# A change to a kernel

A Trainium2 kernel in Tile. Each change is traced through the code before it is run; then its result is given, and at the end why.

## The inputs

From the reference program:

~~~python
D_MODEL = 1024
BATCH = 1
SEQ = 256
DEPTH = 2
GRID_W = 64
CTX_LEN = 256
N_MIXERS = 2
N_A = (DEPTH + 1) // 2
N_B = DEPTH // 2
MLA_HEADS = 8
QK_NOPE = 128
QK_ROPE = 64
V_DIM = 128
QK_DIM = QK_NOPE + QK_ROPE
Q_LORA = 384
KV_LORA = 256
ROPE_THETA = 10000.0
Q_BLOCK = 128
GM_CHUNK = 128
GM_GROUPS = 8
GM_HALF = 2 * D_MODEL
GM_GROUP_DIM = GM_HALF // GM_GROUPS
FFN_HIDDEN = 4 * D_MODEL
N_MOD = 6
EPS = 1e-6
REL_BUCKETS = 32
REL_MAX_EXACT = 16
REL_MAX_DIST = 128
ATTN_HEADS = 8
GLA_HEADS = 4
GLA_DK = 64
GLA_DV = 128
GLA_RANK = 16
GLA_TAU = 16.0
GLA_CHUNK = 64
SWA_HEADS = ATTN_HEADS
SWA_KV_HEADS = 2
SWA_DH = 64
SWA_WINDOW = 128
MOBA_HEADS = ATTN_HEADS
MOBA_KV_HEADS = 2
MOBA_DH = 128
MOBA_BLOCK = 256
MOBA_TOPK = 3
MOBA_Q_CHUNK = 32
A_WIDTH = GLA_HEADS * GLA_DV
B_WIDTH = SWA_HEADS * SWA_DH
C_WIDTH = MOBA_HEADS * MOBA_DH
EVEN_WIDTH = A_WIDTH + B_WIDTH
EVEN_COLS = 2832
ODD_SPLITS = (C_WIDTH, MOBA_KV_HEADS * MOBA_DH, MOBA_KV_HEADS * MOBA_DH, C_WIDTH)
def setup_inputs(seed=0):
    out = dict(first_inputs(seed))
    for name, value in second_inputs(seed + 1).items():
        if name != "x":
            out[name + "_2"] = value
    return out
def setup_inputs(seed=0):
    import zlib
    import numpy as np
    out = dict(_drawn_inputs(seed))
    spreads = {}
    factors = {'ctx': 2.887,
     'norm_mix_g': 2.79,
     'mla_q_a_norm': 8.0,
     'mla_kv_a_norm': 8.0,
     'mla_q_norm': 8.0,
     'mla_k_norm': 8.0,
     'gm_ln_g': 4.91,
     'gm_ln_b': 8.0,
     'gm_bs': 4.926,
     'norm_gain_2': 3.822,
     'final_gain_2': 2.902,
     'rel_bias_2': 3.108,
     'gla_b_up_2': 3.451,
     'gla_norm_gain_2': 8.0,
     'swa_sinks_2': 8.0}
    for name, (base, spread) in spreads.items():
        noise = np.random.default_rng([zlib.crc32(name.encode()), seed]).standard_normal(out[name].shape)
        drawn = base * np.exp(spread * noise) if base else spread * noise
        out[name] = __import__('jax').numpy.asarray(drawn.astype(out[name].dtype))
    for name, factor in factors.items():
        out[name] = (out[name] * factor).astype(out[name].dtype)
    return out
~~~

## The kernel

This version passes the check below. Parts that the changes do not touch are left out, as marked.

~~~python
import math
from contextlib import ExitStack
import numpy as np
import concourse.bass as bass
import concourse.tile as tile
from concourse import mybir
from concourse._compat import with_exitstack
from concourse.masks import make_identity
F32 = mybir.dt.float32
F32R = mybir.dt.float32r
I32 = mybir.dt.int32
BF16 = mybir.dt.bfloat16
AF = mybir.ActivationFunctionType
ALU = mybir.AluOpType
AX = mybir.AxisListType
PSUM = bass.MemoryType.PSUM
DRAM = bass.MemoryType.DRAM
P = 128
D = 1024
S = 256
EPS = 1e-6
SLOT = 1024
# ... lines 23 to 28 stand in the diff
        self.items = []
        self.n_dma = 0
        self.n_prep = 0
# ... lines 32 to 35 left out
        self.limit = 1 << 30
# ... lines 37 to 41 left out
    def raw_item(self, ap, a, b, fn):
        self.items.append(("a", ap, a, b, fn))
# ... lines 44 to 48 left out
        t = self.raw.tile([P, SLOT], F32, name="raw", tag="raw")
# ... lines 50 to 61 left out
            hi = self.hi.tile([P, SLOT], F32R, name="whi", tag="whi")
# ... lines 63 to 72 left out
    def start(self):
        while self.n_dma < min(len(self.items), N_RAW):
            self._dma()
    def upto(self, i):
        while self.n_prep <= min(i, len(self.items) - 1):
            self._prep()
    def get(self, held=0):
        w = self.n_get
        self.n_get += 1
        i = self.order[w]
        first = self.order[w - held]
        last = min(w + AHEAD, len(self.order) - 1, w - held + N_SPLIT - 1)
        self.upto(i)
        self.upto(min(self.order[last], self.limit))
        return self.parts.pop(i)
@with_exitstack
def fused_kernel(ctx: ExitStack, tc: tile.TileContext, a, out):
    nc = tc.nc
    pe, act, dve, pool = nc.tensor, nc.scalar, nc.vector, nc.gpsimd
    const = ctx.enter_context(tc.tile_pool(name="const", bufs=1))
    keep = ctx.enter_context(tc.tile_pool(name="keep", bufs=1))
    rawp = ctx.enter_context(tc.tile_pool(name="rawp", bufs=N_RAW))
# ... lines 95 to 102 stand in the diff
        return accp.tile([P, 512], F32, name="acc", tag="acc")
    def wk():
        return wkp.tile([P, 512], F32, name="wk", tag="wk")
    def small(n, name, dt=F32):
        return sm.tile([P, n], dt, name=name, tag=name)
    def mm(o, l, r, start, stop_):
        pe.matmul(o, l, r, start=start, stop=stop_)
    def mm3(o, l, r, start, stop_):
        mm(o, l[0], r[0], start, False)
        mm(o, l[0], r[1], False, False)
        mm(o, l[1], r[0], False, stop_)
    def split(src, hi, lo):
        act.activation(out=hi, in_=src, func=AF.Copy)
        dve.tensor_tensor(out=lo, in0=src, in1=hi.bitcast(F32), op=ALU.subtract)
    def stt(o, i0, sc, i1, op0, op1, **kw):
        dve.scalar_tensor_tensor(out=o, in0=i0, scalar=sc, in1=i1, op0=op0, op1=op1, **kw)
    def tt(o, i0, i1, op):
        dve.tensor_tensor(out=o, in0=i0, in1=i1, op=op)
    def ts(o, i, s1, s2, op0, op1):
        dve.tensor_scalar(out=o, in0=i, scalar1=s1, scalar2=s2, op0=op0, op1=op1)
    def ts1(o, i, s1, op0):
# ... lines 124 to 158 stand in the diff
            ("mla_kv_a_norm", 2), ("gm_ln_g", 16), ("mla_q_norm", 1), ("mla_k_norm", 1)]]
    col = {}
    with tc.tile_pool(name="vecp", bufs=1) as vecp:
        for i, group in enumerate(VEC):
# ... lines 163 to 165 left out
            for nm, cnt in group:
                src = a[nm]
                if nm in ("mla_q_norm", "mla_k_norm"):
                    src = src[:, 0:P]
                elif len(src.shape) == 2:
                    src = src.rearrange("l (k p) -> (l k) p", p=P)
                else:
                    src = src.rearrange("(k p) -> k p", p=P)
# ... lines 174 to 180 left out
            for nm, cnt in group:
                col[nm] = c[:, r:r + cnt]
                r += cnt
    ada_b = [col["ada_b"][:, i * 48:(i + 1) * 48] for i in range(2)]
    gmix = [col["norm_mix_g"][:, i * 8:(i + 1) * 8] for i in range(2)]
    gffn = [col["norm_ffn_g"][:, i * 8:(i + 1) * 8] for i in range(2)]
    g2 = [col["norm_gain_2"][:, i * 8:(i + 1) * 8] for i in range(2)]
    qag, kvag = col["mla_q_a_norm"], col["mla_kv_a_norm"]
    st = Stream(nc, rawp, hip, lop)
# ... lines 190 to 242 stand in the diff
                st.upto(st.n_prep)
# ... lines 244 to 253 stand in the diff
        n, done = len(weights), 0
        for i, w in enumerate(weights):
            while done < len(e) and done * n <= i * len(e):
                st.items.append(e[done])
                done += 1
            st.weight(*w)
        for x in e[done:]:
# ... lines 261 to 278 stand in the diff
    add(w_ + grid(a["gm_w_in"][0], D, 0, 2048), [(1, 2), (1, 3)])
    add(grid(a["gm_w_out"][0], 2048, 0, D), [(1, 4)])
    add(grid(a["ffn_w1"][1], D, 0, 4096), [(1, 5)])
    add(grid(a["ffn_w2"][1], 4096, 0, D))
    we, wd = a["w_in_even_2"][0], a["w_in_odd_2"][0]
    EV_NAT = [(512, 352), (864, 352), (1216, 336)]
    add([(cols(we, k, 2, c0, cn), 2, cn) for c0, cn in EV_NAT for k in range(0, 8, 2)])
    add(grid(we, D, 256, 512) + grid(we, D, 2064, 2320) + grid(we, D, 2320, 2832) + grid(we, D, 0, 256)
        + grid(we, D, 1552, 2064))
# ... lines 288 to 290 left out
    def finish_tile(k, ps, g, nstat):
        xk = xT[:, k, :]
        if g is not None:
            stt(xk, ps, g[:, k:k + 1], xk, ALU.mult, ALU.add)
        else:
            tt(xk, xk, ps, ALU.add)
        sq = sm.tile([P, S], F32, name="sqx", tag="sqx")
        act.activation(out=sq, in_=xk, func=AF.Square)
        mm(nstat[:, 0:S], ones, sq, k == 0, k == 7)
    def new_stat():
        return stp.tile([P, 512], F32, name="stat", tag="stat")
    def out_proj(kt, rhs, finish):
        for j in range(4):
            y = [acc(), acc()]
            for b in range(kt // 4):
                w = st.get()
                for i in range(2):
                    c = slice(i * P, (i + 1) * P)
                    for k in range(4):
                        kk = b * 4 + k
                        mm3(y[i][:, 0:S], (w[0][:, k, c], w[1][:, k, c]), rhs(kk), kk == 0, kk == kt - 1)
            for i in range(2):
                finish(2 * j + i, y[i][:, 0:S])
    def modulated(stat, scale, shift, hT):
        rb = sm.tile([P, S], F32, name="rstd", tag="rstd", bufs=1)
        rsqrt(rb, stat[:, 0:S], S, 1.0 / D)
        for k in range(8):
            t = sm.tile([P, S], F32, name="modt", tag="modt")
            hi, lo = hT[0][:, k, :], hT[1][:, k, :]
            stt(t, xT[:, k, :], scale[:, k:k + 1], rb, ALU.mult, ALU.mult)
            act.activation(out=hi, in_=t, func=AF.Identity, bias=shift[:, k:k + 1])
            stt(lo, t, shift[:, k:k + 1], hi.bitcast(F32), ALU.add, ALU.subtract)
    def transposed_pair(rhs):
        ws = [st.get(), st.get(1)]
        o = wk()
        for i in range(2):
            c = slice(i * P, (i + 1) * P)
            for k in range(8):
                w = ws[k // 4]
# ... lines 330 to 359 stand in the diff
            ropek = [m0.tile([P, 2, 64], F32, name=f"ropek{i}") for i in range(2)]
            pool.dma_start(out=cosn, in_=a["cos"].rearrange("(t p) d -> p t d", p=P))
# ... lines 362 to 389 stand in the diff
                    sv = sinn[:, t, :].rearrange("p (g h e) -> p g h e", g=2, h=2)
                    gv = g.rearrange("p (g h e) -> p g h e", g=2, h=2)
# ... lines 392 to 439 stand in the diff
                for t in range(2):
                    for k in range(2):
                        kk = k2 * 2 + k
                        tok = slice(t * P, (t + 1) * P)
                        mm3(qa[t][:, 0:384], (hx[0][:, kk, tok], hx[1][:, kk, tok]),
                            (w[0][:, k, :], w[1][:, k, :]), kk == 0, kk == 7)
            for k in range(2):
# ... lines 447 to 578 stand in the diff
            h, t = units[u]
            o = wk()
            for j in range(4):
                pe.transpose(o[:, j * P:(j + 1) * P], e[:, j * P:(j + 1) * P], ident)
            if t == 0:
                PT[h] = m2p.tile([P, 4, S], F32, name="pT", tag="pT")
# ... lines 585 to 626 stand in the diff
    def ffn(i, stat):
        hT = new_hT()
        ada_need(i, 3, 4)
        modulated(stat, mod[i, 4], mod[i, 3], hT)
        with ExitStack() as es:
            fp = es.enter_context(tc.tile_pool(name=f"ffn{i}", bufs=2))
            f1 = es.enter_context(tc.tile_pool(name=f"ffnh{i}", bufs=1))
            hid = [f1.tile([P, 32, S], F32R, name=f"hid{j}") for j in range(2)]
            for g in range(16):
# ... lines 636 to 638 left out
                hh = hid[0][:, 2 * g:2 * g + 2].rearrange("p h t -> p (h t)")
# ... lines 640 to 648 left out
    stat = ffn(0, stat)
# ... lines 650 to 652 left out
    with ExitStack() as es:
        gp = es.enter_context(tc.tile_pool(name="gp", bufs=2))
# ... lines 655 to 723 left out
        stat = new_stat()
        out_proj(16, lambda k: (ug[0][:, k], ug[1][:, k]), lambda k, ps: finish_tile(k, ps, mod[1, 2], stat))
    NB = 384
# ... lines 727 to 729 left out
    with tc.tile_pool(name="brp", bufs=1) as brp:
        rel = brp.tile([33, 8], F32, name="rel")
        tab = brp.tile([33, 2 * NB], F32, name="tab")
# ... lines 733 to 744 left out
        for c0, off in ((0, NB), (P, P), (2 * P, 0)):
# ... lines 746 to 752 left out
    stat = ffn(1, stat)
# ... lines 754 to 762 left out
    def head_softmax(o, h, own_first, scale, pool_, sink=None):
# ... lines 764 to 767 left out
        nm = small(2, "nm2")
# ... lines 769 to 787 left out
        for j, src in enumerate((2, 1, 0) if own_first else (2, 0, 1)):
            pe.transpose(o[:, j * P:(j + 1) * P], s[:, src * P:(src + 1) * P], ident)
        pt = pool_.tile([P, NB], F32, name="hpt", tag="hpt", bufs=3)
# ... lines 791 to 798 left out
            t = sm.tile([P, S], F32, name="modt", tag="modt")
# ... lines 800 to 803 left out
        rb = pool_.tile([P, S], F32, name="rb")
# ... lines 805 to 813 left out
    with ExitStack() as es:
        ep = es.enter_context(tc.tile_pool(name="ep", bufs=1))
        e2 = es.enter_context(tc.tile_pool(name="e2", bufs=2))
# ... lines 817 to 832 left out
        rb, rc, rs = row_factors(stat, ep, 0.125)
# ... lines 834 to 856 left out
        kn = ep.tile([P, 2, 256], F32, name="knat")
# ... lines 858 to 862 left out
        for i in range(2):
# ... lines 864 to 866 left out
            act.activation(out=g, in_=g, func=AF.Silu)
        adT = ep.tile([32, S], F32, name="adT")
        pool.memset(adT, 1.0)
        o = wk()
        for t in range(2):
            pe.transpose(o[0:16, t * P:(t + 1) * P], adn[:, t, :], ident)
        act.activation(out=adT[0:16, :], in_=o[0:16, 0:S], func=AF.Copy)
        z = wk()
        for t in range(2):
# ... lines 876 to 882 stand in the diff
        stt(laf, z, 0.0, z2, ALU.min, ALU.subtract)
        bT = wk()
        for dt_ in range(2):
            for t in range(2):
                mm(bT[:, dt_ * S + t * P:dt_ * S + (t + 1) * P], la[:, t, dt_ * P:(dt_ + 1) * P], U, True, True)
        dif = wk()
        for t in range(2):
            mm(dif[:, t * 256:(t + 1) * 256], V, la[:, t, :], True, True)
        eb = ep.tile([P, 2, S], F32, name="eb")
# ... lines 892 to 899 stand in the diff
        tt(ebr, eb, rb2, ALU.mult)
        tt(kdf, kdf, kn.rearrange("p t d -> p (t d)"), ALU.mult)
        kT = wk()
        for dt_ in range(2):
            for t in range(2):
# ... lines 905 to 911 stand in the diff
        bkT = ep.tile([P, 2, S], F32, name="bkT")
        for t in range(2):
            kv2 = kbv[:, t, 0:128].rearrange("p (g d) -> p g d", g=2)
            for i in range(2):
                pool.tensor_copy(out=kdup[:, t, :, i * 64:(i + 1) * 64], in_=kv2)
        o = wk()
        for g in range(2):
            for t in range(2):
                pe.transpose(o[:, g * S + t * P:g * S + (t + 1) * P], kdup[:, t, g, :], ident)
# ... lines 921 to 996 left out
        sc = {0: swa_s(0), 1: swa_s(1)}
# ... lines 998 to 1013 left out
                tmp = sm.tile([P, S], F32, name="modt", tag="modt")
                tt(tmp, ops[:, 0:S], bgT[:, h // 2, :], ALU.mult)
                split(tmp, cT[0][:, 4 + h // 2], cT[1][:, 4 + h // 2])
        stat = new_stat()
        out_proj(8, lambda k: (cT[0][:, k], cT[1][:, k]), lambda k, ps: finish_tile(k, ps, None, stat))
    with ExitStack() as es:
        op_ = es.enter_context(tc.tile_pool(name="op", bufs=1))
        o2 = es.enter_context(tc.tile_pool(name="o2", bufs=2))
        hT = gained(g2[1])
        rb, rc, rs = row_factors(stat, op_, 128.0 ** -0.5)
# ... lines 1024 to 1048 left out
        sc = {0: mo_s(0), 1: mo_s(1)}
# ... lines 1050 to 1059 left out
            tmp = sm.tile([P, S], F32, name="modt", tag="modt")
# ... lines 1061 to 1069 left out
            xg = sm.tile([P, S], F32, name="modt", tag="modt")
# ... lines 1071 to 1073 left out
                    xn[t][k // 4] = wk() if k else stp.tile([P, 512], F32, name="stat", tag="stat") if t else wk()
# ... lines 1075 to 1094 left out
    inv = (10000.0 ** (-np.arange(0, 32, 2, dtype=f) / f(32))).astype(f)
# ... lines 1096 to 1102 left out
    tab = np.zeros((33, 768), f)
# ... lines 1104 to 1107 left out
    same = s // 64 == t // 64
# ... lines 1109 to 1132 left out
~~~

## The check

Each version is built for the chip and then run in the instruction-level simulator with its race detector on. The run must end, and the outputs must be finite and agree with the reference within bounds. A version can fail by a data race, a semaphore race, a deadlock, NaN or inf, wrong values, a read of memory that it has not written, or a refusal by the build. The simulator fills memory that was never written with NaN and refuses most reads of bytes that still belong to an earlier tile. Tile gives a tile its slot at its first write; tiles of one tag take their slots in the order in which the code first writes them, while other ready work may be reordered; a deadlock over slots is found when the kernel is built.

## Change 1, to the kernel above

~~~diff
--- before.py
+++ after.py
@@ -23,6 +23,8 @@
 N_RAW = 5
 N_SPLIT = 6
 AHEAD = 3
+RS_MAGIC = -551520641.0
+RS_A, RS_B, RS_C, RS_M = -2.668206250168118, 3.2009214969751634, -6.9879606582847655, 0.14064561923549743
 class Stream:
     def __init__(self, nc, raw, hi, lo):
         self.nc, self.raw, self.hi, self.lo = nc, raw, hi, lo
@@ -95,8 +97,8 @@
     hip = ctx.enter_context(tc.tile_pool(name="hip", bufs=N_SPLIT))
     lop = ctx.enter_context(tc.tile_pool(name="lop", bufs=N_SPLIT))
     sm = ctx.enter_context(tc.tile_pool(name="sm", bufs=2))
-    accp = ctx.enter_context(tc.tile_pool(name="accp", bufs=4, space=PSUM))
-    wkp = ctx.enter_context(tc.tile_pool(name="wkp", bufs=3, space=PSUM))
+    accp = ctx.enter_context(tc.tile_pool(name="accp", bufs=3, space=PSUM))
+    wkp = ctx.enter_context(tc.tile_pool(name="wkp", bufs=4, space=PSUM))
     stp = ctx.enter_context(tc.tile_pool(name="stp", bufs=1, space=PSUM))
     dram = ctx.enter_context(tc.tile_pool(name="dram", bufs=1, space=DRAM))
     def acc():
@@ -124,35 +126,40 @@
         dve.tensor_scalar(out=o, in0=i, scalar1=s1, scalar2=None, op0=op0)
     def rsqrt(o, ss, n, inv, mul=1.0, pool_=None):
         pool_ = pool_ or sm
-        v = pool_.tile([P, n], F32, name="rv", tag=f"rv{n > 8}")
-        t = pool_.tile([P, n], F32, name="rt", tag=f"rt{n > 8}")
-        y = pool_.tile([P, n], I32, name="ry", tag=f"ry{n > 8}")
-        ts(v, ss, inv, EPS, ALU.mult, ALU.add)
-        ts(y, v.bitcast(I32), -0.5, 1597463007.0, ALU.mult, ALU.add)
+        v = pool_.tile([P, n], F32, name="rv", tag=f"rv{n > 16}")
+        t = pool_.tile([P, n], F32, name="rt", tag=f"rt{n > 16}")
+        y = pool_.tile([P, n], I32, name="ry", tag=f"ry{n > 16}")
+        sc = 1.0 / (RS_M * mul) ** 2
+        ts(v, ss, inv * sc, EPS * sc, ALU.mult, ALU.add)
+        ts(y, v.bitcast(I32), -0.5, RS_MAGIC, ALU.mult, ALU.add)
         yf = y.bitcast(F32)
-        z = 1.0
-        for _ in range(3):
+        def w():
             if n == 1:
                 stt(t, yf, v, yf, ALU.mult, ALU.mult)
             else:
                 tt(t, yf, yf, ALU.mult)
                 tt(t, t, v, ALU.mult)
-            stt(yf, t, -3.0 * z * z, yf, ALU.add, ALU.mult)
-            z = -2.0 * z * z * z
-        ts1(o, yf, mul / z, ALU.mult)
+        w()
+        stt(t, t, RS_A, t, ALU.add, ALU.mult)
+        stt(yf, t, RS_B, yf, ALU.add, ALU.mult)
+        w()
+        stt(o, t, RS_C, yf, ALU.add, ALU.mult)
     def square_sum(src, dst):
         j = sm.tile([P, D], BF16, name="junk", tag="junk", bufs=1)
         n = src.shape[-1]
         act.activation(out=j[:, :n], in_=src, func=AF.Square, accum_out=dst)
-    cc = const.tile([P, 8, 2], F32, name="cc")
+    cc = const.tile([P, 8, 32], F32, name="cc")
+    pool.memset(cc, 0.0)
     craw = const.tile([P, 2, 8], F32, name="craw")
     nc.sync.dma_start(out=craw[:, 0, :], in_=a["c"].rearrange("o (p j) -> p (o j)", j=8))
     nc.sync.dma_start(out=craw[:, 1, :], in_=a["c_ctx"].rearrange("(p j) -> p j", j=8))
-    act.activation(out=cc.rearrange("p j s -> p s j"), in_=craw, func=AF.Silu)
+    act.activation(out=cc[:, :, 0:2].rearrange("p j s -> p s j"), in_=craw, func=AF.Silu)
     ident = const.tile([P, P], F32, name="ident")
     make_identity(nc, ident)
     ones = const.tile([P, P], F32, name="ones")
     pool.memset(ones, 1.0)
+    sel = const.tile([P, 2], F32, name="sel")
+    dve.tensor_reduce(out=sel, in_=ident.rearrange("p (q r) -> p r q", q=4)[:, 0:2, :], axis=AX.X, op=ALU.add)
     xT = keep.tile([P, 8, S], F32, name="xT")
     VEC = [[("ada_b", 96)],
            [("norm_mix_g", 16), ("norm_ffn_g", 16), ("norm_gain_2", 16), ("final_gain_2", 8), ("mla_q_a_norm", 3),
@@ -190,53 +197,38 @@
     def cols(w, k0, kn, c0, cn):
         return w[k0 * P:(k0 + kn) * P, c0:c0 + cn].rearrange("(k p) n -> p k n", p=P)
     adw = [a["ada_w"][i].rearrange("(p j) n -> p j n", j=8) for i in range(2)]
-    ada_ps = {}
-    def first_ada(chunk, k):
-        def fn(v):
-            if chunk == 0:
-                ada_ps[k] = wk()
-            o = ada_ps[k]
-            for j in range(8):
-                mm(o[0:2, chunk * P:(chunk + 1) * P], cc[:, j, :], v[:, j, :], j == 0, j == 7)
-        return fn
     ada_acc = {}
     ada_pending = []
-    mod, half_done = {}, set()
-    def ada_mac(i, chunk, half, j2):
+    mod = {}
+    def ada_mac(i, chunk, j):
         def fn(v):
-            if j2 == 0:
+            if j == 0:
                 if len(ada_pending) > 1:
                     ada_drain(1)
-                t = keep.tile([P, 512], F32, name="adaacc", tag="adaacc", bufs=2)
-                ada_acc[i, chunk, half] = t
+                t = keep.tile([P, D], F32, name="adaacc", tag="adaacc", bufs=2)
+                ada_acc[i, chunk] = t
                 ts1(t, v[:, 0, :], cc[:, 0, 0:1], ALU.mult)
             else:
-                t = ada_acc[i, chunk, half]
-                stt(t, v[:, 0, :], cc[:, j2, 0:1], t, ALU.mult, ALU.add)
-            stt(t, v[:, 1, :], cc[:, j2 + 1, 0:1], t, ALU.mult, ALU.add)
-            if j2 == 6:
-                ada_pending.append((i, chunk, half))
+                t = ada_acc[i, chunk]
+                stt(t, v[:, 0, :], cc[:, j, 0:1], t, ALU.mult, ALU.add)
+            if j == 7:
+                ada_pending.append((i, chunk))
         return fn
     def ada_drain(n=99):
         while ada_pending and n > 0:
             n -= 1
-            i, chunk, half = ada_pending.pop(0)
-            t = ada_acc.pop((i, chunk, half))
-            o = wk()
-            for k in range(4):
+            i, chunk = ada_pending.pop(0)
+            t = ada_acc.pop((i, chunk))
+            o = wk()
+            for k in range(8):
                 mm(o[:, k:k + 1], t[:, k * P:(k + 1) * P], ones[:, 0:1], True, True)
-            if half == 0:
-                mod[i, chunk] = const.tile([P, 8], F32, name=f"mod{i}_{chunk}")
-                half_done.add((i, chunk))
-            else:
-                half_done.discard((i, chunk))
-            ks = slice(half * 4, half * 4 + 4)
-            c = mod[i, chunk][:, ks]
-            tt(c, o[:, 0:4], ada_b[i][:, chunk * 8 + half * 4:chunk * 8 + half * 4 + 4], ALU.add)
+            c = const.tile([P, 8], F32, name=f"mod{i}_{chunk}")
+            mod[i, chunk] = c
+            tt(c, o[:, 0:8], ada_b[i][:, chunk * 8:chunk * 8 + 8], ALU.add)
             if chunk in (1, 4):
-                stt(c, c, 1.0, (gmix[i] if chunk == 1 else gffn[i])[:, ks], ALU.add, ALU.mult)
+                stt(c, c, 1.0, gmix[i] if chunk == 1 else gffn[i], ALU.add, ALU.mult)
     def ada_need(i, *chunks):
-        while any((i, c) not in mod or (i, c) in half_done for c in chunks):
+        while any((i, c) not in mod for c in chunks):
             if ada_pending:
                 ada_drain(1)
             else:
@@ -244,10 +236,8 @@
     def ada_items(lst):
         r = []
         for i, chunk in lst:
-            for half in range(2):
-                c0 = chunk * D + half * 512
-                for j in range(0, 8, 2):
-                    r.append(("a", adw[i][:, j:j + 2, c0:c0 + 512], 2, 512, ada_mac(i, chunk, half, j)))
+            for j in range(8):
+                r.append(("a", adw[i][:, j:j + 1, chunk * D:(chunk + 1) * D], 1, D, ada_mac(i, chunk, j)))
         return r
     def add(weights, extra=()):
         e = ada_items(extra)
@@ -261,18 +251,14 @@
             st.items.append(x)
     def grid(w, rows, c0, c1, kt=4, cn=256):
         return [(cols(w, k, kt, c, cn), kt, cn) for c in range(c0, c1, cn) for k in range(0, rows // P, kt)]
-    for k in range(8):
-        for chunk in (0, 1):
-            st.raw_item(adw[0][:, :, chunk * D + k * P:chunk * D + (k + 1) * P], 8, P, first_ada(chunk, k))
-        if k == 0:
-            add([(cols(a["mla_wkv_a"][0], k2, 2, 0, 320), 2, 320) for k2 in range(0, 8, 2)])
+    add([(cols(a["mla_wkv_a"][0], k2, 2, 0, 320), 2, 320) for k2 in range(0, 8, 2)])
     add([(cols(a["mla_wq_a"][0], k2, 2, 0, 384), 2, 384) for k2 in range(0, 8, 2)])
-    w_ = []
-    for p in range(4):
-        w_ += [(cols(a["mla_wq_b"][0], 0, 2, p * 384, 384), 2, 384), (cols(a["mla_wq_b"][0], 2, 1, p * 384, 384), 1, 384),
-               (cols(a["mla_wkv_b"][0], 0, 2, p * 512, 512), 2, 512)]
-    add(w_, [(0, 2), (0, 3), (0, 4)])
-    add(grid(a["mla_wo"][0], D, 0, D))
+    wq = [[(cols(a["mla_wq_b"][0], 0, 2, p * 384, 384), 2, 384), (cols(a["mla_wq_b"][0], 2, 1, p * 384, 384), 1, 384)]
+          for p in range(4)]
+    wkv = [[(cols(a["mla_wkv_b"][0], 0, 2, p * 512, 512), 2, 512)] for p in range(4)]
+    add(wkv[0] + wq[0])
+    add(wq[1] + wq[2] + wq[3] + wkv[1] + wkv[2] + wkv[3], [(0, 2), (0, 3)])
+    add(grid(a["mla_wo"][0], D, 0, D), [(0, 4)])
     add(grid(a["ffn_w1"][0], D, 0, 4096), [(0, 5), (1, 0)])
     add(grid(a["ffn_w2"][0], 4096, 0, D), [(1, 1)])
     w_ = [(cols(a["gm_w_in"][0], k, 2, 2048 + n * 512, 512), 2, 512) for n in range(4) for k in range(0, 8, 2)]
@@ -330,30 +316,42 @@
                 mm3(o[:, i * S:(i + 1) * S], (w[0][:, k % 4, c], w[1][:, k % 4, c]), (rhs[0][:, k], rhs[1][:, k]),
                     k == 0, k == 7)
         return o
-    st.start()
     with ExitStack() as es:
         m1 = es.enter_context(tc.tile_pool(name="m1", bufs=1))
         cqT = [m1.tile([P, 3, S], F32R, name=f"cqT{i}") for i in range(2)]
         ckT = [m1.tile([P, 2, 512], F32R, name=f"ckT{i}") for i in range(2)]
         kpe = m1.tile([P, 4, 64], F32, name="kpe")
         sspe = m1.tile([P, 4], F32, name="sspe")
+        rk = m1.tile([P, 4], F32, name="rk")
+        rq = m1.tile([P, 2], F32, name="rq")
+        rq2 = m1.tile([P, 2], F32, name="rq2")
         ropeq = [m1.tile([P, 2, 64], F32, name=f"ropeq{i}") for i in range(2)]
         qk1 = m1.tile([P, 1], F32, name="qk1")
         tt(qk1, col["mla_q_norm"], col["mla_k_norm"], ALU.mult)
-        def rope(dst, src, tab, t, heads):
-            b = lambda ap: ap.unsqueeze(1).to_broadcast([P, heads, 16])
-            tmp = sm.tile([P, heads, 64], F32, name=f"rtmp{heads}", tag="rtmp", bufs=1)
-            for g in range(2):
-                for h in range(2):
-                    o0, s0 = g * 32 + h * 16, g * 32 + (1 - h) * 16
-                    tt(tmp[:, :, o0:o0 + 16], src[:, :, s0:s0 + 16], b(tab[1][:, t, o0:o0 + 16]), ALU.mult)
-            tt(dst, src, tab[0][:, t, :].unsqueeze(1).to_broadcast([P, heads, 64]), ALU.mult)
-            tt(dst, dst, tmp, ALU.add)
+        def rope(dst, src, tab, t, heads, rot):
+            b = lambda ap, n: ap.unsqueeze(1).to_broadcast([P, heads] + n)
+            g = lambda ap: ap.rearrange("p h (g f e) -> p h g f e", g=2, f=2)
+            tg = tab[1][:, t, :].rearrange("p (g f e) -> p g f e", g=2, f=2)
+            for f in range(2):
+                tt(g(rot)[:, :, :, f], g(src)[:, :, :, 1 - f], b(tg[:, :, f], [2, 16]), ALU.mult)
+            tt(dst, src, b(tab[0][:, t, :], [64]), ALU.mult)
+            tt(dst, dst, rot, ALU.add)
+        def gained_split(o, g, hi, lo):
+            act.activation(out=hi, in_=o, func=AF.Copy, scale=g)
+            stt(lo, o, g, hi.bitcast(F32), ALU.mult, ALU.subtract)
         with ExitStack() as e0:
             m0 = e0.enter_context(tc.tile_pool(name="m0", bufs=1))
             xc = m0.tile([P, 4, D], F32, name="xc")
-            nc.scalar.dma_start(out=xc[:, 0:2], in_=a["x"][0].rearrange("(t p) d -> p t d", p=P))
-            nc.scalar.dma_start(out=xc[:, 2:4], in_=a["ctx"][0].rearrange("(t p) d -> p t d", p=P))
+            for t4 in range(4):
+                nc.scalar.dma_start(out=xc[:, t4], in_=a["x" if t4 < 2 else "ctx"][0, t4 % 2 * P:(t4 % 2 + 1) * P, :])
+            adr = {}
+            def ada_dma(k):
+                adr[k] = m0.tile([P, 8, 2, P], F32, name="adr", tag="adr", bufs=3)
+                for chunk in range(2):
+                    nc.sync.dma_start(out=adr[k][:, :, chunk], in_=adw[0][:, :, chunk * D + k * P:chunk * D + (k + 1) * P])
+            for k in range(3):
+                ada_dma(k)
+            st.start()
             cosn = m0.tile([P, 2, 64], F32, name="cosn")
             sinn = m0.tile([P, 2, 64], F32, name="sinn")
             gpe = m0.tile([P, 2, 64], F32, name="gpe")
@@ -362,28 +360,57 @@
             pool.dma_start(out=sinn, in_=a["sin"].rearrange("(t p) d -> p t d", p=P))
             for i, nm in enumerate(("mla_q_norm", "mla_k_norm")):
                 pool.dma_start(out=gpe[:, i, :], in_=a[nm][0:1, 128:192].to_broadcast([P, 64]))
-            nT = m0.tile([P, 8, 512], F32, name="nT")
+            nx = m0.tile([P, 4, D], F32, name="nx")
             hx = [m0.tile([P, 8, S], F32R, name=f"hx{i}") for i in range(2)]
             rr = m0.tile([P, 4], F32, name="rr")
             ss4 = m0.tile([P, 4], F32, name="ss4")
-            for hf in range(2):
-                for t in range(2):
-                    square_sum(xc[:, hf * 2 + t, :], ss4[:, hf * 2 + t:hf * 2 + t + 1])
-                rsqrt(rr[:, hf * 2:hf * 2 + 2], ss4[:, hf * 2:hf * 2 + 2], 2, 1.0 / D)
-            def to_T(src, dst, t4):
-                for k4 in range(2):
-                    o = wk()
-                    for k in range(4):
-                        kk = k4 * 4 + k
-                        pe.transpose(o[:, k * P:(k + 1) * P], src[:, kk * P:(kk + 1) * P], ident)
-                    act.activation(out=dst[:, k4 * 4:k4 * 4 + 4, t4 * P:(t4 + 1) * P],
-                                   in_=o.rearrange("p (k t) -> p k t", k=4), func=AF.Copy)
             for t4 in range(4):
-                if t4 < 2:
-                    to_T(xc[:, t4], xT, t4)
-                ts1(xc[:, t4], xc[:, t4], rr[:, t4:t4 + 1], ALU.mult)
-                to_T(xc[:, t4], nT, t4)
-            for dst, gi in ((ropeq, 0), (ropek, 1)):
+                c = slice(t4, t4 + 1)
+                square_sum(xc[:, t4, :], ss4[:, c])
+                rsqrt(rr[:, c], ss4[:, c], 1, 1.0 / D)
+                ts1(nx[:, t4], xc[:, t4], rr[:, c], ALU.mult)
+            kva = [acc(), acc(), acc(), stp.tile([P, 512], F32, name="stat", tag="stat")]
+            wkv = None
+            for k in range(8):
+                w = adr.pop(k)
+                o = wk()
+                for j in range(8):
+                    q = slice(j % 4 * 32, j % 4 * 32 + 32)
+                    mm(o[q, 0:S], cc[:, j, :], w[:, j].rearrange("p c n -> p (c n)"), j < 4, j >= 4)
+                if k + 3 < 8:
+                    ada_dma(k + 3)
+                m2 = m0.tile([P, S], F32, name="m2", tag="m2", bufs=2)
+                act.activation(out=m2, in_=o[:, 0:S], func=AF.Copy)
+                o = wk()
+                for chunk in range(2):
+                    mm(o[:, chunk * 2:chunk * 2 + 2], m2[:, chunk * P:(chunk + 1) * P], sel, True, True)
+                mc = m0.tile([P, 4], F32, name="mc", tag="mc", bufs=2)
+                ts1(mc[:, 0:2], o[:, 0:2], ada_b[0][:, k:k + 1], ALU.add)
+                ts(mc[:, 2:4], o[:, 2:4], ada_b[0][:, 8 + k:9 + k], 1.0, ALU.add, ALU.add)
+                ts1(mc[:, 2:4], mc[:, 2:4], gmix[0][:, k:k + 1], ALU.mult)
+                o = wk()
+                for t4 in range(4):
+                    pe.transpose(o[:, t4 * P:(t4 + 1) * P], nx[:, t4, k * P:(k + 1) * P], ident)
+                hc = [m0.tile([P, S], F32R, name=f"hc{i}", tag=f"hc{i}", bufs=2) for i in range(2)]
+                for s_, (hi, lo) in enumerate(((hx[0][:, k, :], hx[1][:, k, :]), hc)):
+                    t = sm.tile([P, S], F32, name="modt", tag="modt")
+                    ts(t, o[:, s_ * S:(s_ + 1) * S], mc[:, 2 + s_:3 + s_], mc[:, s_:s_ + 1], ALU.mult, ALU.add)
+                    split(t, hi, lo)
+                if k % 2 == 0:
+                    wkv = st.get()
+                for t4 in range(4):
+                    tok = slice(t4 % 2 * P, (t4 % 2 + 1) * P)
+                    hk = [hx[i][:, k, tok] if t4 < 2 else hc[i][:, tok] for i in range(2)]
+                    mm3(kva[t4][:, 0:320], hk, (wkv[0][:, k % 2, :], wkv[1][:, k % 2, :]), k == 0, k == 7)
+            ssk = m0.tile([P, 4], F32, name="ssk")
+            ckn = m0.tile([P, 4, 256], F32, name="ckn")
+            rot = m0.tile([P, 1, 64], F32, name="rot")
+            for t4 in range(4):
+                dve.tensor_copy(out=ckn[:, t4, :], in_=kva[t4][:, 0:256])
+                square_sum(kva[t4][:, 0:256], ssk[:, t4:t4 + 1])
+                square_sum(kva[t4][:, 256:320], sspe[:, t4:t4 + 1])
+            rsqrt(rk, ssk, 4, 1.0 / 256)
+            for dst, gi in ((ropek, 1), (ropeq, 0)):
                 g = gpe[:, gi, :]
                 tt(dst[0], cosn, g.unsqueeze(1).to_broadcast([P, 2, 64]), ALU.mult)
                 for t in range(2):
@@ -392,48 +419,12 @@
                     dv = dst[1][:, t, :].rearrange("p (g h e) -> p g h e", g=2, h=2)
                     stt(dv[:, :, 0, :], sv[:, :, 0, :], -1.0, gv[:, :, 1, :], ALU.mult, ALU.mult)
                     tt(dv[:, :, 1, :], sv[:, :, 1, :], gv[:, :, 0, :], ALU.mult)
-            kva = [acc() for _ in range(4)]
-            wkv = None
-            for k in range(8):
-                st.limit = 2 * k + 1 + (4 if k > 0 else 0)
-                st.upto(st.limit)
-                m2 = m0.tile([2, S], F32, name="m2", tag="m2", bufs=2)
-                act.activation(out=m2, in_=ada_ps.pop(k)[0:2, 0:S], func=AF.Copy)
-                o = wk()
-                for chunk in range(2):
-                    pe.transpose(o[:, chunk * 2:chunk * 2 + 2], m2[:, chunk * P:(chunk + 1) * P], ident[0:2, 0:2])
-                mc = m0.tile([P, 4], F32, name="mc", tag="mc", bufs=2)
-                ts1(mc[:, 0:2], o[:, 0:2], ada_b[0][:, k:k + 1], ALU.add)
-                ts(mc[:, 2:4], o[:, 2:4], ada_b[0][:, 8 + k:9 + k], 1.0, ALU.add, ALU.add)
-                ts1(mc[:, 2:4], mc[:, 2:4], gmix[0][:, k:k + 1], ALU.mult)
-                hc = [m0.tile([P, S], F32R, name=f"hc{i}", tag=f"hc{i}", bufs=2) for i in range(2)]
-                for s_, (hi, lo) in enumerate(((hx[0][:, k, :], hx[1][:, k, :]), hc)):
-                    t = sm.tile([P, S], F32, name="modt", tag="modt")
-                    ts(t, nT[:, k, s_ * S:(s_ + 1) * S], mc[:, 2 + s_:3 + s_], mc[:, s_:s_ + 1], ALU.mult, ALU.add)
-                    split(t, hi, lo)
-                if k % 2 == 0:
-                    wkv = st.get()
-                for t4 in range(4):
-                    tok = slice(t4 % 2 * P, (t4 % 2 + 1) * P)
-                    hk = [hx[i][:, k, tok] if t4 < 2 else hc[i][:, tok] for i in range(2)]
-                    mm3(kva[t4][:, 0:320], hk, (wkv[0][:, k % 2, :], wkv[1][:, k % 2, :]), k == 0, k == 7)
-            st.limit = 1 << 30
-            ssk = m0.tile([P, 4], F32, name="ssk")
-            rk = m0.tile([P, 4], F32, name="rk")
-            ckn = m0.tile([P, 4, 256], F32, name="ckn")
-            kraw = m0.tile([P, 2, 64], F32, name="kraw")
             for t4 in range(4):
-                square_sum(kva[t4][:, 0:256], ssk[:, t4:t4 + 1])
-                square_sum(kva[t4][:, 256:320], sspe[:, t4:t4 + 1])
-            rsqrt(rk, ssk, 4, 1.0 / 256)
-            for t4 in range(4):
-                act.activation(out=ckn[:, t4, :], in_=kva[t4][:, 0:256], func=AF.Copy, scale=rk[:, t4:t4 + 1])
+                src = kva[t4][:, 256:320]
                 if t4 < 2:
-                    act.activation(out=kraw[:, t4, :], in_=kva[t4][:, 256:320], func=AF.Copy)
+                    rope(kpe[:, t4:t4 + 1, :], src.unsqueeze(1), ropek, t4, 1, rot)
                 else:
-                    tt(kpe[:, t4, :], kva[t4][:, 256:320], gpe[:, 1, :], ALU.mult)
-            for t in range(2):
-                rope(kpe[:, t:t + 1, :], kraw[:, t:t + 1, :], ropek, t, 1)
+                    tt(kpe[:, t4, :], src, gpe[:, 1, :], ALU.mult)
             qa = [wk(), wk()]
             for k2 in range(4):
                 w = st.get()
@@ -447,132 +438,126 @@
                 o = acc()
                 for t4 in range(4):
                     pe.transpose(o[:, t4 * P:(t4 + 1) * P], ckn[:, t4, k * P:(k + 1) * P], ident)
-                tmp = m0.tile([P, 512], F32, name="tmp4", tag="tmp4", bufs=2)
-                ts1(tmp, o, kvag[:, k:k + 1], ALU.mult)
-                split(tmp, ckT[0][:, k, :], ckT[1][:, k, :])
+                gained_split(o, kvag[:, k:k + 1], ckT[0][:, k, :], ckT[1][:, k, :])
             ssq = m0.tile([P, 2], F32, name="ssq")
-            rq = m0.tile([P, 2], F32, name="rq")
             cqn = m0.tile([P, 2, 384], F32, name="cqn")
             for t in range(2):
+                act.activation(out=cqn[:, t, :], in_=qa[t][:, 0:384], func=AF.Copy)
                 square_sum(qa[t][:, 0:384], ssq[:, t:t + 1])
             rsqrt(rq, ssq, 2, 1.0 / 384)
-            for t in range(2):
-                act.activation(out=cqn[:, t, :], in_=qa[t][:, 0:384], func=AF.Copy, scale=rq[:, t:t + 1])
+            tt(rq2, rq, rq, ALU.mult)
             for k in range(3):
-                o = acc()
+                o = wk()
                 for t in range(2):
                     pe.transpose(o[:, t * P:(t + 1) * P], cqn[:, t, k * P:(k + 1) * P], ident)
-                tmp = m0.tile([P, 512], F32, name="tmp4", tag="tmp4", bufs=2)
-                ts1(tmp[:, 0:S], o[:, 0:S], qag[:, k:k + 1], ALU.mult)
-                split(tmp[:, 0:S], cqT[0][:, k, :], cqT[1][:, k, :])
+                gained_split(o[:, 0:S], qag[:, k:k + 1], cqT[0][:, k, :], cqT[1][:, k, :])
+            for t in range(2):
+                for k4 in range(2):
+                    o = wk()
+                    for k in range(4):
+                        kk = k4 * 4 + k
+                        pe.transpose(o[:, k * P:(k + 1) * P], xc[:, t, kk * P:(kk + 1) * P], ident)
+                    act.activation(out=xT[:, k4 * 4:k4 * 4 + 4, t * P:(t + 1) * P],
+                                   in_=o.rearrange("p (k t) -> p k t", k=4), func=AF.Copy)
         m2p = es.enter_context(tc.tile_pool(name="m2p", bufs=2))
         m3p = es.enter_context(tc.tile_pool(name="m3p", bufs=1))
-        oT = [m3p.tile([P, 8, S], F32R, name=f"oT{i}") for i in range(2)]
-        pair = {}
-        def pair_tiles(p):
-            d = {}
-            for i in range(2):
-                d["qn", i] = m2p.tile([P, 2, S], F32R, name=f"qn{i}", tag=f"qn{i}")
-                d["qp", i] = m2p.tile([P, S], F32R, name=f"qp{i}", tag=f"qp{i}")
-                d["kn", i] = m2p.tile([P, 2, 512], F32R, name=f"kn{i}", tag=f"kn{i}")
-                d["kp", i] = m2p.tile([P, 512], F32R, name=f"kp{i}", tag=f"kp{i}")
-            d["v"] = m2p.tile([P, 4, 2, P], F32, name="v", tag="v")
-            pair[p] = d
+        qn = [m3p.tile([P, 8, S], F32R, name=f"qn{i}") for i in range(2)]
+        qp = [m3p.tile([P, 4, S], F32R, name=f"qp{i}") for i in range(2)]
+        rqh = m3p.tile([P, 4, 2, 2], F32, name="rqh")
+        kv = {}
         def proj_q(p):
-            d = pair[p]
             wa, wb = st.get(), st.get(1)
-            ps = [acc(), acc()]
+            q = m2p.tile([P, 2, 2, 192], F32, name="q", tag="q")
+            ss = small(4, "ssqh")
             for t in range(2):
+                ps = acc()
                 tok = slice(t * P, (t + 1) * P)
                 for k in range(3):
                     w = (wa[0][:, k], wa[1][:, k]) if k < 2 else (wb[0][:, 0], wb[1][:, 0])
-                    mm3(ps[t][:, 0:384], (cqT[0][:, k, tok], cqT[1][:, k, tok]), w, k == 0, k == 2)
-            ss = small(4, "ssqh")
-            r = small(4, "rqh")
+                    mm3(ps[:, 0:384], (cqT[0][:, k, tok], cqT[1][:, k, tok]), w, k == 0, k == 2)
+                act.activation(out=q[:, t].rearrange("p h d -> p (h d)"), in_=ps[:, 0:384], func=AF.Copy)
+                for h in range(2):
+                    square_sum(ps[:, h * 192:(h + 1) * 192], ss[:, t * 2 + h:t * 2 + h + 1])
+            qr = m2p.tile([P, 2, 2, 64], F32, name="qr", tag="qr", bufs=1)
+            rot = m2p.tile([P, 2, 64], F32, name="rotq", tag="rotq", bufs=1)
             for t in range(2):
+                rope(qr[:, t], q[:, t, :, 128:192], ropeq, t, 2, rot)
+            o = wk()
+            for h in range(2):
+                for t in range(2):
+                    pe.transpose(o[:, (h * 2 + t) * P:(h * 2 + t + 1) * P], q[:, t, h, 0:128], ident)
+            gained_split(o, qk1, *[qn[i][:, 2 * p:2 * p + 2].rearrange("p h t -> p (h t)") for i in range(2)])
+            o = wk()
+            for t in range(2):
+                pe.transpose(o[:, t * P:(t + 1) * P], qr[:, t].rearrange("p h e -> p (h e)"), ident)
+            split(o[:, 0:S], qp[0][:, p], qp[1][:, p])
+            ssv = ss.rearrange("p (t h) -> p t h", t=2)
+            r = rqh[:, p]
+            tt(ssv, ssv, rq2.unsqueeze(2).to_broadcast([P, 2, 2]), ALU.mult)
+            rsqrt(r.rearrange("p t h -> p (t h)"), ss, 4, 1.0 / 192, mul=192.0 ** -0.5)
+            tt(r, r, rq.unsqueeze(2).to_broadcast([P, 2, 2]), ALU.mult)
+        def proj_kv(p):
+            w = st.get()
+            n = m2p.tile([P, 4, 2, 2, P], F32, name="kvn", tag="kvn")
+            ss = small(8, "ssk8")
+            r = small(8, "rk8")
+            for t4 in range(4):
+                ps = acc()
+                tok = slice(t4 * P, (t4 + 1) * P)
+                for k in range(2):
+                    mm3(ps, (ckT[0][:, k, tok], ckT[1][:, k, tok]), (w[0][:, k], w[1][:, k]), k == 0, k == 1)
+                act.activation(out=n[:, t4].rearrange("p h s d -> p (h s d)"), in_=ps, func=AF.Copy,
+                               scale=rk[:, t4:t4 + 1])
                 for h in range(2):
-                    square_sum(ps[t][:, h * 192:(h + 1) * 192], ss[:, t * 2 + h:t * 2 + h + 1])
-            rsqrt(r, ss, 4, 1.0 / 192, mul=192.0 ** -0.5)
-            qs = []
-            for t in range(2):
-                q = m2p.tile([P, 2, 192], F32, name=f"q{t}", tag=f"q{t}", bufs=1)
-                tt(q, ps[t][:, 0:384].rearrange("p (h d) -> p h d", h=2),
-                   r[:, t * 2:t * 2 + 2].unsqueeze(2).to_broadcast([P, 2, 192]), ALU.mult)
-                qr = m2p.tile([P, 2, 64], F32, name=f"qr{t}", tag=f"qr{t}", bufs=1)
-                rope(qr, q[:, :, 128:192], ropeq, t, 2)
-                qs.append((q, qr))
-            d["q"] = qs
-        def proj_kv(p, half):
-            d = pair[p]
-            if half == 0:
-                d["w"] = st.get()
-            w = d["w"]
-            ps = [acc(), acc()]
+                    square_sum(n[:, t4, h, 0], ss[:, t4 * 2 + h:t4 * 2 + h + 1])
+            s3 = ss.rearrange("p (t h) -> p t h", t=4)
+            tt(s3, s3, sspe.unsqueeze(2).to_broadcast([P, 4, 2]), ALU.add)
+            rsqrt(r, ss, 8, 1.0 / 192)
+            r3 = r.rearrange("p (t h) -> p t h", t=4).unsqueeze(3)
+            kr = m2p.tile([P, 4, 2, 64], F32, name="kr", tag="kr")
+            for t4 in range(4):
+                for h in range(2):
+                    act.activation(out=n[:, t4, h, 0], in_=n[:, t4, h, 0], func=AF.Copy,
+                                   scale=r[:, t4 * 2 + h:t4 * 2 + h + 1])
+            tt(kr, kpe.unsqueeze(2).to_broadcast([P, 4, 2, 64]), r3.to_broadcast([P, 4, 2, 64]), ALU.mult)
+            kv[p] = {"n": n, "kr": kr}
+        def trans_k(p):
+            d = kv[p]
             for i in range(2):
-                tok = slice((half * 2 + i) * P, (half * 2 + i + 1) * P)
-                for k in range(2):
-                    mm3(ps[i], (ckT[0][:, k, tok], ckT[1][:, k, tok]), (w[0][:, k], w[1][:, k]), k == 0, k == 1)
-            ss = small(4, "ssk4")
-            r = small(4, "rk4")
-            for i in range(2):
-                for h in range(2):
-                    square_sum(ps[i][:, h * 256:h * 256 + 128], ss[:, i * 2 + h:i * 2 + h + 1])
-            for i in range(2):
-                ts1(ss[:, i * 2:i * 2 + 2], ss[:, i * 2:i * 2 + 2], sspe[:, half * 2 + i:half * 2 + i + 1], ALU.add)
-            rsqrt(r, ss, 4, 1.0 / 192)
-            for i in range(2):
-                t4 = half * 2 + i
-                v = ps[i].rearrange("p (h e) -> p h e", h=2)
-                rb = r[:, i * 2:i * 2 + 2].unsqueeze(2)
-                k = m2p.tile([P, 2, 128], F32, name=f"k{t4}", tag=f"k{t4}", bufs=1)
-                tt(k, v[:, :, 0:128], rb.to_broadcast([P, 2, 128]), ALU.mult)
-                kr = m2p.tile([P, 2, 64], F32, name=f"kr{t4}", tag=f"kr{t4}", bufs=1)
-                tt(kr, kpe[:, t4, :].unsqueeze(1).to_broadcast([P, 2, 64]), rb.to_broadcast([P, 2, 64]), ALU.mult)
-                act.activation(out=d["v"][:, t4], in_=v[:, :, 128:256], func=AF.Copy)
-                d["k", t4] = (k, kr)
-        def proj_T(p):
-            d = pair[p]
+                d["kn", i] = m2p.tile([P, 2, 512], F32R, name=f"kn{i}", tag=f"kn{i}")
+                d["kp", i] = m2p.tile([P, 512], F32R, name=f"kp{i}", tag=f"kp{i}")
             for h in range(2):
                 o = wk()
                 for t4 in range(4):
-                    pe.transpose(o[:, t4 * P:(t4 + 1) * P], d["k", t4][0][:, h, :], ident)
+                    pe.transpose(o[:, t4 * P:(t4 + 1) * P], d["n"][:, t4, h, 0], ident)
                 split(o, d["kn", 0][:, h, :], d["kn", 1][:, h, :])
             o = wk()
             for t4 in range(4):
-                pe.transpose(o[:, t4 * P:(t4 + 1) * P], d["k", t4][1].rearrange("p h e -> p (h e)"), ident)
+                pe.transpose(o[:, t4 * P:(t4 + 1) * P], d["kr"][:, t4].rearrange("p h e -> p (h e)"), ident)
             split(o, d["kp", 0], d["kp", 1])
-            o = wk()
-            for h in range(2):
-                for t in range(2):
-                    pe.transpose(o[:, (h * 2 + t) * P:(h * 2 + t + 1) * P], d["q"][t][0][:, h, 0:128], ident)
-            tmp = m2p.tile([P, 512], F32, name="tmp4", tag="tmp4", bufs=1)
-            ts1(tmp, o, qk1, ALU.mult)
-            split(tmp, d["qn", 0].rearrange("p h t -> p (h t)"), d["qn", 1].rearrange("p h t -> p (h t)"))
-            o = wk()
-            for t in range(2):
-                pe.transpose(o[:, t * P:(t + 1) * P], d["q"][t][1].rearrange("p h e -> p (h e)"), ident)
-            split(o[:, 0:S], d["qp", 0], d["qp", 1])
         units = [(h, t) for h in range(8) for t in range(2)]
         S_ps, P_sb, PT = {}, {}, {}
         def a_scores(u):
             h, t = units[u]
-            d, hh = pair[h // 2], h % 2
-            o = acc()
+            d, hh = kv[h // 2], h % 2
+            o = wk()
             tok = slice(t * P, (t + 1) * P)
             r = slice(hh * 64, hh * 64 + 64)
-            mm3(o, (d["qn", 0][:, hh, tok], d["qn", 1][:, hh, tok]), (d["kn", 0][:, hh], d["kn", 1][:, hh]),
-                True, False)
-            mm3(o, (d["qp", 0][r, tok], d["qp", 1][r, tok]), (d["kp", 0][r], d["kp", 1][r]), False, True)
+            mm3(o, (qn[0][:, h, tok], qn[1][:, h, tok]), (d["kn", 0][:, hh], d["kn", 1][:, hh]), True, False)
+            mm3(o, (qp[0][r, h // 2, tok], qp[1][r, h // 2, tok]), (d["kp", 0][r], d["kp", 1][r]), False, True)
             S_ps[u] = o
         def a_softmax(u):
             o = S_ps.pop(u)
+            h, t = units[u]
             nm = small(1, "nm")
+            r = rqh[:, h // 2, t, h % 2:h % 2 + 1]
             dve.tensor_reduce(out=nm, in_=o, axis=AX.X, op=ALU.max, negate=True)
+            tt(nm, nm, r, ALU.mult)
             e = m2p.tile([P, 512], F32, name="pr", tag="pr", bufs=3)
             s = small(1, "psum_")
-            act.activation(out=e, in_=o, func=AF.Exp, bias=nm, accum_out=s)
+            act.activation(out=e, in_=o, func=AF.Exp, bias=nm, scale=r, accum_out=s)
             dve.reciprocal(out=s, in_=s)
-            ts1(e, e, s, ALU.mult)
+            act.activation(out=e, in_=e, func=AF.Copy, scale=s)
             P_sb[u] = e
         def a_trans(u):
             e = P_sb.pop(u)
@@ -585,42 +570,38 @@
             tok = slice(t * P, (t + 1) * P)
             act.activation(out=PT[h][:, :, tok], in_=o.rearrange("p (k q) -> p k q", k=4), func=AF.Copy)
         def a_out(h):
-            d, hh = pair[h // 2], h % 2
+            d, hh = kv[h // 2], h % 2
             pt = PT.pop(h)
             o = acc()
             for j in range(4):
-                mm(o[:, 0:S], d["v"][:, j, hh], pt[:, j], j == 0, j == 3)
-            split(o[:, 0:S], oT[0][:, h], oT[1][:, h])
-        pair_tiles(0)
+                mm(o[:, 0:S], d["n"][:, j, hh, 1], pt[:, j], j == 0, j == 3)
+            split(o[:, 0:S], qn[0][:, h], qn[1][:, h])
+        proj_kv(0)
         proj_q(0)
-        proj_kv(0, 0)
-        proj_kv(0, 1)
-        proj_T(0)
+        trans_k(0)
         a_scores(0)
+        a_scores(1)
         a_softmax(0)
-        a_scores(1)
+        for p in range(1, 4):
+            proj_q(p)
         for u in range(16):
             p, i = u // 4, u % 4
+            if u % 2 == 0 and u > 0:
+                a_out(u // 2 - 1)
             if p + 1 < 4:
                 if i == 0:
-                    pair_tiles(p + 1)
-                    proj_q(p + 1)
-                elif i == 1:
-                    proj_kv(p + 1, 0)
-                    proj_kv(p + 1, 1)
+                    proj_kv(p + 1)
                 elif i == 2:
-                    proj_T(p + 1)
+                    trans_k(p + 1)
             if u + 1 < 16:
                 a_softmax(u + 1)
             if u + 2 < 16:
                 a_scores(u + 2)
             a_trans(u)
-            if u % 2 == 0 and u > 0:
-                a_out(u // 2 - 1)
         a_out(7)
         ada_need(0, 2)
         stat = new_stat()
-        out_proj(8, lambda k: (oT[0][:, k], oT[1][:, k]), lambda k, ps: finish_tile(k, ps, mod[0, 2], stat))
+        out_proj(8, lambda k: (qn[0][:, k], qn[1][:, k]), lambda k, ps: finish_tile(k, ps, mod[0, 2], stat))
     late = ctx.enter_context(tc.tile_pool(name="late", bufs=1))
     def new_hT():
         return [late.tile([P, 8, S], F32R, name=f"hT{i}", tag=f"hT{i}") for i in range(2)]
@@ -876,7 +857,9 @@
             mm(z[:, t * 256:(t + 1) * 256], adT[0:17, t * P:(t + 1) * P], wup, True, True)
         la = ep.tile([P, 2, 256], F32, name="la")
         laf = la.rearrange("p t d -> p (t d)")
-        z2 = ep.tile([P, 512], F32, name="z2")
+        kd = ep.tile([P, 2, 256], F32, name="kd")
+        kdf = kd.rearrange("p t d -> p (t d)")
+        z2 = kdf
         act.activation(out=z2, in_=z, func=AF.Abs)
         act.activation(out=z2, in_=z2, func=AF.Exp, scale=-1.0)
         act.activation(out=z2, in_=z2, func=AF.Ln, bias=1.0)
@@ -892,8 +875,6 @@
         ebf = eb.rearrange("p k t -> p (k t)")
         ebr = ep.tile([P, 2, S], F32, name="ebr")
         enb = ep.tile([P, 512], F32, name="enb")
-        kd = ep.tile([P, 2, 256], F32, name="kd")
-        kdf = kd.rearrange("p t d -> p (t d)")
         act.activation(out=ebf, in_=bT, func=AF.Exp)
         act.activation(out=enb, in_=bT, func=AF.Exp, scale=-1.0)
         act.activation(out=kdf, in_=dif, func=AF.Exp)
@@ -905,7 +886,7 @@
                 pe.transpose(kT[:, dt_ * S + t * P:dt_ * S + (t + 1) * P], kn[:, t, dt_ * P:(dt_ + 1) * P], ident)
         ke = ep.tile([P, 2, S], F32, name="ke")
         tt(ke.rearrange("p k t -> p (k t)"), kT, enb, ALU.mult)
-        qe = ep.tile([P, 2, S], F32, name="qe")
+        qe = ebr
         o = transposed_pair(hT)
         stt(qe.rearrange("p k t -> p (k t)"), o, 0.125, ebr.rearrange("p k t -> p (k t)"), ALU.mult, ALU.mult)
         kdup = ep.tile([P, 2, 2, P], F32, name="kdup")
~~~

### Trace

1. Hunks in order.
 - Constants `RS_MAGIC`, `RS_A..RS_M`.
 - PSUM pools: `accp` 4→3, `wkp` 3→4.
 - `rsqrt` rewritten; tags `rv/rt/ry{n > 16}`.
 - `cc` widened to [P,8,32] and memset; new `sel`.
 - ada items become one row j by 1024 columns; `adaacc` [P,1024], 2 slots; `half_done` removed.
 - Stream order: `wkv[0]`, `wq[0]`, then `wq[1..3]`, `wkv[1..3]`; `(0, 4)` moves to `mla_wo`.
 - m0 block: `adr` tiles (3 slots), `nx`, quadrant matmuls, `kva` takes the "stat" bank, rope from PSUM.
 - Attention: `qn`, `qp`, `rqh` persistent; `kvn`; scores in `wk`; output into `qn`; `a_out` moved up.
 - GLA: `z2 = kdf`, `qe = ebr`.

2. PSUM banks: 3+4+1 = 8, as before. `kva = [acc(), acc(), acc(), stp.tile(...)]` fills acc and stat. The k loop then uses only `wk()`. The next `acc()` is in the `ckn` transposes, after the reads of `kva` by `tensor_copy`, `square_sum` and `rope`. `qa` takes two wk and the `cqn` transposes a third. The next "stat" writer is `out_proj`. Left-out code that might hold four acc tiles cannot be seen.

3. `rsqrt`: does the negative magic work? 1597463007 − 2^31 = −550020641; the new value is 1.5e6 lower. So y is the negated guess, low by about 12%, and w = y²v lies near 0.71 to 0.85. At w = 0.8: 0.64 − 2.1346 + 3.2009 = 1.7063, times sqrt(0.8) gives 1.5262. At 0.72: 1.7982·0.8485 = 1.5258. At 0.9: 1.5269. The first step is flat. Then t = 2.329, t + C = −4.659, and the product with −1.526 is 7.110; times RS_M 0.140646 is 1.0000. Since 3t + C is about 0, the second step squares the remaining error. `sc = 1.0 / (RS_M * mul) ** 2` scales v, giving mul/sqrt(x). The integers stay near −1.1e9, inside int32. The sign and the factor both come out right.

4. Quadrant ada. `cc[:, j, :]` is 128×32, output `o[q, 0:S]` with q = 0, 32, 64, 96. j = 0..3 start, j = 4..7 accumulate in the same quadrants. Could the start for j=1 erase quadrant 0's bits, making j=4 overwrite? The Trainium skill's PSUM page puts the zero region at the bank by the quadrants written, so groups in different quadrants of one bank are independent. All four use one row tile (K=128), and that page allows column tiles to share a bank. Columns 2..31 of `cc` are zero from `pool.memset(cc, 0.0)`, so all 128 rows of `m2` are finite. `sel[p, r]` sums ident[p, 32q+r] over q, which is 1 where p mod 32 = r; `mm(o, m2, sel)` therefore adds the four quadrants into [128,2]. `mc[:, 0:2]` is shift and `2:4` scale, as before.

5. `adr`: k=0..2 load first; `ada_dma(k + 3)` follows the matmuls that read tile k, so slot reuse waits only on earlier work. `st.get()` at k = 0, 2, 4, 6 takes the four `mla_wkv_a` weights, first in the stream. `nx` is xc·rr; `ts(t, o, mc scale, mc shift)` reads one PSUM input. This closes.

6. Norm algebra. `ckn` is now raw, and `proj_kv` applies `scale=rk` after the projection, which is linear in it. `ss + sspe` uses the scaled k and the raw kpe sum, as before. For q: ss·rq², rsqrt with mul 192^-0.5, then `r·rq`; softmax uses `scale=r` and `nm = -max·r` with r > 0. `rk`, `rq`, `rq2`, `sspe` live in m1, so they outlive m0.

7. Rope shapes: `g(src)[:, :, :, 1 - f]` is [P,heads,2,16], and `tg[:, :, f]` broadcasts to the same. At most three free dims, one PSUM input. `kr`'s tensor_tensor has [4,2,64], also three. Legal by the printed operands.

8. Stream pulls: `proj_kv(0)` takes wkv[0], `proj_q(0)` wq[0] (two), `proj_q(1..3)` six more, then one wkv per pair. That equals the item order. ada: 16 items among 9 weights; chunk 2 completes before the last wkv weight. `adaacc`: chunks A and B are pending, and the third start drains A before the first write. Two slots suffice. For `(0, 4)`, item i precedes weight i of 8, so `ada_need(0, 3, 4)` finds it pending or done.

9. Slots in attention. Prologue: scores 0 and 1, softmax 0, so one wk is held during `proj_q(1..3)`; the rest rotate in three. Loop: softmax(u+1) frees, scores(u+2) and `a_trans` take; at most two are held. For `kvn`, at u=4 `a_out(1)` comes before `proj_kv(2)`, which reuses pair 0's slot; at u=8 `a_out(3)` precedes `proj_kv(3)`. `trans_k(1)` at u=2 precedes `a_scores(4)`. PT: PT[h] is first written at u=2h, and its slot's reader `a_out(h-2)` was at 2h−2. No cycle over slots.

10. `split(o, qn[0][:, h], ...)` overwrites head h's query at u=2h+2; the last score reader of h is `a_scores(2h+1)`, issued at u=2h−1. That write-after-read is tracked on one tile, and `out_proj` reads `qn` after `a_out(7)`.

11. GLA: `z2` is last read in `stt(laf, z, 0.0, z2, ...)`; `kdf` is rewritten later by Exp of `dif`, which depends on `la`. `qe = ebr` is an elementwise in-place stt. Uses of `ebr` in the left-out lines cannot be seen.

12. Space. m0: three of 16384 (xc, nx, hx) + 24576 + about 16100 = 89.9 KB. m2p+m3p: 67072 + 24640 = 91712, against 88064 before. With stream 69632, m1 about 16500, xT 8192, adaacc 8192 and sm about 14000, that is roughly 208.2 KB plus const of a few KB, against about 212,800 bytes. Const and sm have unseen members, so the total cannot be closed. In the ep phase adaacc adds 4096 and cc 960; z2 and qe give back 4096 and rtmp 512, a growth of about 448 bytes.

13. Weighing: no certain fault is found. The riskiest new access is the four open groups in one bank, closed by the per-quadrant zero region with `j < 4` starting each quadrant once. The second is the kvn slot reuse, closed by `a_out(u // 2 - 1)` standing before `proj_kv(p + 1)`. The remaining doubt is a refusal for lack of SBUF. The forecast is a pass.

Verdict before the run: it passes the check (chance of passing: 77 in 100).

### Result

The version passed the check.

## Why change 1 passed

A near version deadlocked:

~~~text
DeadlockException: Deadlock detected!
Tile kvn_1586 (needed by I-1596, InstActivation from kernel.py::509) is waiting for a slot of tag 'kvn' (without tag= or offset=, a tile's tag is its name) of pool 'm2p' (bufs=2); all of that tag's slots are held by kvn_1385, kvn_877.
Tile whi_2117 (needed by I-2119, InstActivation from kernel.py::66) is waiting for a slot of tag 'whi' (without tag= or offset=, a tile's tag is its name) of pool 'hip' (bufs=6); all of that tag's slots are held by whi_1275, whi_1287, whi_1379, whi_1580, whi_1788, whi_2084.
[cut]
~~~

From that version to this one:

~~~diff
--- before.py
+++ after.py
@@ -587,4 +587,6 @@
         for u in range(16):
             p, i = u // 4, u % 4
+            if u % 2 == 0 and u > 0:
+                a_out(u // 2 - 1)
             if p + 1 < 4:
                 if i == 0:
@@ -597,6 +599,4 @@
                 a_scores(u + 2)
             a_trans(u)
-            if u % 2 == 0 and u > 0:
-                a_out(u // 2 - 1)
         a_out(7)
         ada_need(0, 2)
~~~

The risk is slot reuse of `kvn`: `m2p` has `bufs=2`, so the tile of pair 2 needs pair 0's slot. That tile also carries the values, and their last reader is `a_out(1)`, through `d["n"][:, j, hh, 1]`. In this version `a_out(u // 2 - 1)` opens the trip, so at u=4 `a_out(1)` stands before `proj_kv(2)`. At u=8 `a_out(3)` stands before `proj_kv(3)` in the same way.

The near version differs only in placing that call after `a_trans(u)`. Its message shows kvn_1586 waiting while kvn_877 and kvn_1385 hold both slots, which fits the third tile, pair 2, at u=4. `a_out(1)` could not run ahead, likely because of `acc`: `proj_kv(2)` first writes four `acc` tiles, the pool has three slots, and tiles of one tag are first written in code order. The `acc` tile of `a_out(1)` comes after those four. The matmul results wait for the activation that writes `n`, that activation waits for the slot, and the slot waits for `a_out(1)`. The `acc` part does not appear in the cut message. The `whi` line is likely the weight stream stalled behind it.

The deciding rule, slots held until the last reader and first writes in code order, comes from the stated Tile behaviour and the message.

On a chip. No chip run of this version is shown, and a pass in the simulator leaves that open.

The trace in hindsight. Step 9 decided it: "at u=4 `a_out(1)` comes before `proj_kv(2)`" is the line that separates the two versions. It did not say why a later `a_out` could not simply run early, which likely lies in the order of `acc` tiles.

Step 3 is false in one number: "w = y²v lies near 0.71 to 0.85". Recounted from the magic, w runs from about 0.754 to 0.848. The step's flatness test covers that range, so its conclusion stands.

Step 12 rested on unseen const and sm members; the build settles that the space fits. Steps 2 and 11 left unseen `acc` and `ebr` uses open; the build settles that the `acc` slots do not deadlock, and the passing run settles the `ebr` uses for the simulator.

To carry over. When one rotating tile comes to carry data with a later reader, check that this last reader stands in the code before the first write that reuses its slot, and that the reader's own PSUM tile is not queued behind tiles held by that blocked write.
